# A change to a kernel

A Trainium2 kernel in raw Bass. Each change is traced through the code before it is run; then its result is given, and at the end why.

## The inputs

From the reference program:

~~~python
D_MODEL = 1024
BATCH = 1
SEQ = 512
DEPTH = 1
MIX_WIDTH = D_MODEL
CONV_CH = MIX_WIDTH // 2
RWKV_CH = MIX_WIDTH - CONV_CH
RWKV_HEAD = 64
RWKV_HEADS = RWKV_CH // RWKV_HEAD
CONV_WIDTH = 31
LORA_W = 64
LORA_A = 64
LORA_G = 128
RWKV_PROJ = 3 * RWKV_CH + LORA_W + LORA_A + LORA_G
IN_PROJ = 2 * CONV_CH + RWKV_PROJ
RWKV_SPLITS = [RWKV_CH, 2 * RWKV_CH, 3 * RWKV_CH, 3 * RWKV_CH + LORA_W, 3 * RWKV_CH + LORA_W + LORA_A]
PEER_HEADS = 8
PEER_NKEYS = 128
PEER_EXPERTS = PEER_NKEYS * PEER_NKEYS
PEER_DQ = 256
PEER_TOPK = 16
PEER_CHUNK = 128
RMS_EPS = 1e-6
LN_EPS = 1e-5
GN_EPS = 64e-5
F32 = jnp.float32
DEPTH_2 = 2
N_A = DEPTH_2 // 2
N_B = DEPTH_2 - N_A
DIFF_HEADS = 8
DIFF_HEAD_DIM = 64
DIFF_V_DIM = 2 * DIFF_HEAD_DIM
DIFF_QK_WIDTH = DIFF_HEADS * 2 * DIFF_HEAD_DIM
DIFF_V_WIDTH = DIFF_HEADS * DIFF_V_DIM
MLA_HEADS = 8
MLA_NOPE = 128
MLA_ROPE = 64
MLA_V = 128
Q_LORA = 384
KV_LORA = 256
D_FF = 4 * D_MODEL
ROPE_THETA = 10000.0
EPS = 1e-6
SUBLN_EPS = 1e-5
def setup_inputs(seed=0):
    out = dict(first_inputs(seed))
    for name, value in second_inputs(seed + 1).items():
        if name != "x":
            out[name + "_2"] = value
    return out
def setup_inputs(seed=0):
    import zlib
    import numpy as np
    out = dict(_drawn_inputs(seed))
    spreads = {}
    factors = {'norm_mix_g': 4.313,
     'conv_ln_w': 4.015,
     'conv_ln_b': 3.507,
     'rwkv_a0': 3.829,
     'rwkv_k_k': 2.708,
     'rwkv_k_a': 2.687,
     'rwkv_gn_w': 7.374,
     'rwkv_gn_b': 3.138,
     'norm_ffn_g': 8.0,
     'attn_norm_g_2': 3.04,
     'lambda_q2_2': 8.0,
     'lambda_k2_2': 6.97,
     'subln_g_2': 4.493,
     'kv_in_norm_g_2': 8.0,
     'kv_norm_g_2': 8.0,
     'q_norm_g_2': 8.0,
     'mlp_norm_g_2': 2.766,
     'final_norm_g_2': 8.018,
     'lambda_q1_2': 6.306,
     'lambda_k1_2': 3.106}
    for name, (base, spread) in spreads.items():
        noise = np.random.default_rng([zlib.crc32(name.encode()), seed]).standard_normal(out[name].shape)
        drawn = base * np.exp(spread * noise) if base else spread * noise
        out[name] = __import__('jax').numpy.asarray(drawn.astype(out[name].dtype))
    for name, factor in factors.items():
        out[name] = (out[name] * factor).astype(out[name].dtype)
    return out
~~~

## The kernel

This version passes the check below. Parts that the changes do not touch are left out, as marked.

~~~python
from contextlib import ExitStack
import itertools
import math
import numpy as np
import concourse.bass as bass
from concourse import mybir
F32 = mybir.dt.float32
F32R = mybir.dt.float32r
U32 = mybir.dt.uint32
ALU = mybir.AluOpType
ACT = mybir.ActivationFunctionType
AX = mybir.AxisListType.X
D, S_ = 1024, 512
WIN_ORDER = (2, 3, 0, 1, 10, 6, 7, 4, 5, 8, 9)
NEG = -1.0e30
NBANK = 8
# ... lines 17 to 21 left out
A_U = 5504
A_W0 = A_U + 8192
A_RAW = A_W0 + 8192
# ... lines 25 to 27 left out
A_GEL = A_G + 4096
# ... lines 29 to 67 left out
TILES = {"ada_w": (2048, 24, 8), "w_in": (2048, 11, 8), "w_out": (2048, 4, 8), "peer_w_q": (2048, 8, 8),
# ... lines 69 to 89 left out
    def tick(self, name, key=None, by=1):
        self.n[name] = self.n.get(name, 0) + by
        if key is not None:
            self.mark(name, key)
        return self.sem(name), by
    def mark(self, name, key):
        at = (name, key)
        assert not self.sure or self.value[at] == self.n[name], at
        self.value[at] = self.n[name]
    def at(self, name, key):
        return self.sem(name), self.value[(name, key)] if self.sure else 1
# ... lines 101 to 109 left out
        for i, key in enumerate(names):
# ... lines 111 to 116 left out
        for key in tail_keys(h):
# ... lines 118 to 121 left out
        up, down = f"w_up_{i}", f"w_down_{i}"
# ... lines 123 to 131 left out
    last, before = {4: None, 5: None, 6: None, 7: None}, {}
    keys = [k for k in plan if len(k) == 3]
    for key in keys:
# ... lines 135 to 139 left out
        slot = min(slots, key=lambda s: -1 if last[s] is None else plan[last[s]][0])
        before[key], last[slot] = last[slot], key
        plan[key] = plan[key][0:2] + (slot,)
    return before
class Net:
# ... lines 145 to 147 left out
        self.tick, self.mark, self.at, self.last = c.tick, c.mark, c.at, c.last
# ... lines 149 to 151 left out
        self.spot, self.turn = {}, 0
        self.used, self.emptied = {}, {}
        self.place_of, self.nbank, self.banks, self.freed = {}, 0, NBANK, [()] * NBANK
# ... lines 155 to 157 left out
        self.ps = ctx.enter_context(nc.psum_tensor("ps", [128, NBANK, 512], F32))
        m = plain("kept", 0, A_U)
        self.xT = fmat(m[:, 0:4096])
        self.const = m[:, 4096:4096 + NC1]
        at = 4096 + NC1
# ... lines 163 to 168 left out
        self.uh, self.ul = fmat(split("uh", A_U, 4096)[:, :]), fmat(split("ul", A_U + 4096, 4096)[:, :])
        self.wh, self.wl = [], []
# ... lines 171 to 183 left out
        self.gel = [scr[:, A_GEL - A_W2 + 512 * i:A_GEL - A_W2 + 512 * i + 512] for i in range(4)]
        self.A = [(self.uh[:, k, :], self.ul[:, k, :]) for k in range(8)]
        self.B = [(self.th[k // 4][:, k % 4, :], self.tl[k // 4][:, k % 4, :]) for k in range(8)]
        self.un = plain("un", A_U, A_U + 8192)[:, :]
        self.w01 = plain("w01", A_W0, A_W0 + 8192)[:, :]
    def C(self, name):
        a = CCOL[name]
        return self.const[:, a:a + 128] if a < NC1 else self.masks[:, a - NC1:a - NC1 + 128]
# ... lines 192 to 202 left out
        before, self.freed[b], self.place_of[tile] = self.freed[b], freed, b
# ... lines 204 to 216 left out
        width, slot = TILES[name][0], self.plan[key][1]
        before = self.before(key, 1)
# ... lines 219 to 223 left out
    def act_hi(self, e, key):
        n, slot, h = self.plan[key]
        width = TILES[key[0]][0]
        e.wait_ge(*self.at(f"raw{slot}", key))
        before = self.before(key, 2)
# ... lines 229 to 231 left out
    def pool_lo(self, e, key):
        n, slot, h = self.plan[key]
# ... lines 234 to 237 left out
    def parts(self, key, n):
        h, width = self.plan[key][2], TILES[key[0]][0]
        return tuple(a[:, 0:width].rearrange("p (k n) -> p k n", n=n) for a in (self.wh[h], self.wl[h]))
    @staticmethod
    def terms(wh, wl, xh, xl):
        return [(wh, xh), (wh, xl), (wl, xh)]
    def pe_gemm(self, e, name, chunks, x, ready, S, freed, first=None):
        width, n, nk = TILES[name]
        cw = width // nk
        for c in chunks:
            wh, wl = self.parts((name, c), cw)
# ... lines 249 to 264 left out
        b, before = self.bank(tile, freed)
# ... lines 266 to 276 left out
        b, before = self.bank(tile, freed)
# ... lines 278 to 285 left out
        b, before = self.bank(tile, freed)
# ... lines 287 to 303 left out
        at = []
# ... lines 305 to 324 left out
        b, before = self.bank(tile, freed)
        for f in before:
            e.wait_ge(*self.at(*f))
        for n, (w, ready) in enumerate(parts):
# ... lines 329 to 340 left out
        b, before = self.bank(tile, freed)
        for f in before:
            e.wait_ge(*self.at(*f))
        at = 0
        for w, ready in parts:
# ... lines 346 to 352 left out
        for row, ready in rows:
# ... lines 354 to 362 left out
        at = 0
        for first, n in spans:
# ... lines 365 to 394 left out
        S, D_ = "mix_act", "mix_dve"
# ... lines 396 to 431 left out
        S = "mix_pool"
# ... lines 433 to 447 left out
    def dve_mix(self, e):
        S, A_, P_ = "mix_dve", "mix_act", "mix_pe"
# ... lines 450 to 459 left out
        e.tensor_copy(r, self.bk("sums")[:, 0:4]).then_inc(*self.tick(S, "sums"))
# ... lines 461 to 492 left out
        for c in WIN_ORDER:
            for j in (2 * c, 2 * c + 1):
                if 4 <= j < 8:
                    continue
                ps = self.bk(("w_in", j))
# ... lines 498 to 506 left out
                dst = self.shifted(i)
# ... lines 508 to 516 left out
    def dve_conv(self, e, n, S):
        gated = fmat(self.half(9))
        for i, sh in self.conv_todo[:n]:
            acc = self.ps[:, 4 + i, sh:]
# ... lines 521 to 528 left out
    def pe_mix(self, e):
        S, D_ = "mix_pe", "mix_dve"
# ... lines 531 to 541 left out
        parts = [(self.half(places[n]), [(made, ("made", n))]) for n, made in ((1, "mix_pool"), (4, "mix_pool"), (7, D_))]
# ... lines 543 to 548 left out
    def pe_prep(self, e):
        S, A_, D_ = "prep_pe", "prep_act", "prep_dve"
        lo, sq = fmat(self.half(6)[:, 0:1024]), fmat(self.half(18))
        R = [self.half(17)[:, 0:512], self.half(17)[:, 512:1024]]
        def row(*chunks):
            parts = []
            for c in chunks:
                slot = self.plan[("ada_w", c)][1]
# ... lines 557 to 573 left out
        parts = [(self.half(i), [("mix_pool", ("made", 8 + n))]) for n, i in enumerate((1, 2, 3, 7, 5))]
# ... lines 575 to 596 left out
    def act_prep(self, e):
        S, D_, P_ = "prep_act", "prep_dve", "prep_pe"
        h = self.half
        k_, lo, g, conv = fmat(h(10)), fmat(h(6)[:, 0:1024]), fmat(h(5)), fmat(h(8))
# ... lines 601 to 630 left out
        S = "prep_pool"
# ... lines 632 to 636 left out
        S, A_, P_ = "prep_dve", "prep_act", "prep_pe"
# ... lines 638 to 732 left out
    def pe_four(self, e, tile, pairs, ready, freed):
        b, before = self.bank(tile, freed)
        for f in list(before) + list(ready):
            e.wait_ge(*self.at(*f))
        for q in range(4):
            terms = pairs(q)
# ... lines 739 to 741 left out
    def pe_invert(self, e, g):
        D_, A_, G_ = "chunk_dve", "chunk_act", "chunk_pool"
# ... lines 744 to 756 left out
        for name, src, ready in (("TB", Bb, []), ("TK", KM, [(A_, (g, "KM"))]), ("TV", VW, [(G_, (g, "VW"))])):
# ... lines 758 to 767 left out
        for lv in (2, 4, 8, 16, 32):
# ... lines 769 to 776 left out
            for cc in range(2):
                ready = [(A_, (g, "W", lv, cc))]
# ... lines 779 to 787 left out
        S, P_ = "chunk_act", "chunk_pe"
# ... lines 789 to 795 left out
        for name, src, dst in (("Bb", h(2), Bb), ("KM", h(3), KM)):
# ... lines 797 to 803 left out
        for name, dst in (("TB", TB), ("TK", TK), ("TV", TV)):
# ... lines 805 to 818 left out
        S, P_, D_ = "chunk_pool", "chunk_pe", "chunk_dve"
# ... lines 820 to 842 left out
        S, P_ = "chunk_dve", "chunk_pe"
# ... lines 844 to 852 left out
        for name, src, dst in (("Ab", h(1), Ab), ("Rb", h(0), Rb)):
# ... lines 854 to 897 left out
    def pe_run(self, e, g):
        D_, A_ = "chunk_dve", "chunk_act"
        Ab, Rb, TB, TK, TV, XT, NT, RBT, RKT = self.sets[g % 2]
        m4, ident = self.m4, self.C("ident")
        for cc in range(2):
# ... lines 903 to 905 left out
            ready = [state, (A_, (g, "TV", 1)), (D_, (g, "RBT", 1))]
# ... lines 907 to 924 left out
        S, P_ = "chunk_act", "chunk_pe"
# ... lines 926 to 939 left out
        S, P_ = "chunk_dve", "chunk_pe"
# ... lines 941 to 973 left out
        S = "chunk_pe"
# ... lines 975 to 982 left out
        S = "chunk_pool"
# ... lines 984 to 991 left out
        S = "chunk_dve"
# ... lines 993 to 999 left out
        S, D_ = "chunk_pe", "chunk_dve"
        conv, x2 = fmat(self.half(8)), self.shared[5]
        b, before = self.bank("cmean", (D_, "cmean"))
# ... lines 1003 to 1017 left out
        S, D_ = "chunk_act", "chunk_dve"
# ... lines 1019 to 1037 left out
        S, P_, A_ = "chunk_dve", "chunk_pe", "chunk_act"
# ... lines 1039 to 1075 left out
    def pe_out(self, e):
        S, D_, A_ = "out_pe", "out_dve", "out_act"
# ... lines 1078 to 1087 left out
        def ready(k):
            return (D_, ("ul", k))
# ... lines 1090 to 1092 left out
        S, D_, P_ = "out_act", "out_dve", "out_pe"
# ... lines 1094 to 1118 left out
        S, A_, P_ = "out_dve", "out_act", "out_pe"
# ... lines 1120 to 1159 left out
    def act_before_norm(self, e, j, S, D_, x_done, dst=None, gain=None, second=None, ready=()):
# ... lines 1161 to 1178 left out
    def dve_before_norm(self, e, j, S, A_, dst=None, gain=None, two=False):
# ... lines 1180 to 1184 left out
            e.tensor_tensor(g[0], g[0], g[1] if two else g[1 + j % 2], ALU.add).then_inc(*self.tick(S, ("acc", j)))
        if dst is not None:
            hi, lo = dst[j]
# ... lines 1188 to 1224 left out
        self.sums = [un[:, 6144 + 1024 * i:7168 + 1024 * i] for i in range(2)]
# ... lines 1226 to 1273 left out
    def pe_peer(self, e):
        S, D_, A_ = "peer_pe", "peer_dve", "peer_act"
        first = self.pe_choose(e, 0)
# ... lines 1277 to 1284 left out
        for tt in range(4):
            for half in range(2):
# ... lines 1287 to 1289 left out
                for k in range(4):
                    c = self.ps[:, b, 128 * k:128 * k + 128]
                    hi, lo = self.A[4 * half + k]
# ... lines 1293 to 1302 left out
    def act_peer(self, e):
        S, D_, P_ = "peer_act", "peer_dve", "peer_pe"
        first = self.act_choose(e, 0)
# ... lines 1306 to 1331 left out
        S = "peer_pool"
# ... lines 1333 to 1338 left out
    def dve_peer(self, e):
        S, A_, P_ = "peer_dve", "peer_act", "peer_pe"
        first = self.dve_choose(e, 0)
# ... lines 1342 to 1371 left out
        S, D_, A_ = "peer_pe", "peer_dve", "peer_act"
# ... lines 1373 to 1398 left out
        S, P_, D_ = "peer_act", "peer_pe", "peer_dve"
# ... lines 1400 to 1418 left out
    def dve_top16(self, e, rows, S):
        for half in range(2):
            parts = [(s_, v_[:, 8 * half:8 * half + 8], i_[:, 8 * half:8 * half + 8]) for s_, v_, i_ in rows]
# ... lines 1422 to 1432 left out
        S, P_, A_ = "peer_dve", "peer_pe", "peer_act"
# ... lines 1434 to 1465 left out
        for src, side, dst in ((a_u, 0, self.i1), (b_u, 1, self.i2)):
# ... lines 1467 to 1488 left out
        S = "peer_pool"
        lows = [k for k in self.keys if len(k) == 3]
        at = 0
# ... lines 1492 to 1511 left out
        for key in lows[at:]:
# ... lines 1513 to 1516 left out
        S, D_, A_ = "peer_pe", "peer_dve", "peer_act"
# ... lines 1518 to 1535 left out
        S = "peer_pe"
# ... lines 1537 to 1547 left out
        S, D_, P_ = "peer_act", "peer_dve", "peer_pe"
# ... lines 1549 to 1572 left out
        S, c, k = "peer_act", slice(n % 128, n % 128 + 1), n % 128
# ... lines 1574 to 1590 left out
    def dve_rows(self, e):
        S, A_, P_ = "peer_dve", "peer_act", "peer_pe"
        for n in range(-1, 512 + LAG):
            if n + 1 < 512:
                self.dve_dot(e, n + 1)
            if 0 <= n < 512 and self.both_add(n):
                v, w, acc = self.rows[self.row_of(n)][:, 1536:2048], self.weight[:, n % 128:n % 128 + 1], self.ps[:, 7, :]
# ... lines 1598 to 1600 left out
                    e.tensor_scalar(acc, v, w, None, ALU.mult).then_inc(*self.tick(S, ("acc", n)))
# ... lines 1602 to 1610 left out
        S, r = "peer_dve", self.row_of(n)
# ... lines 1612 to 1629 left out
    def tail_tiles(self):
# ... lines 1631 to 1645 left out
        un, ring, gel = A_U, A_RAW, A_GEL
        halves = []
        B, A = (cols(split(f"ts{i}", a, 4096), 256) for i, a in enumerate((t, u)))
# ... lines 1649 to 1678 left out
    def slot(self, tile, freed):
        b, before = self.bank(tile, freed)
        return self.ps[:, b, :], before
    def bh(self, tile, n=256):
        return self.ps[:, self.place_of.get(tile, 0), 0:n]
    def act_ahead(self, e, name, c, h):
        done = self.plan[(name, c, h)][0]
# ... lines 1686 to 1729 stand in the diff
        return self.small[:, 176 + i:177 + i]
    def tail_spread(self, e, H, tile, S, D_, freed):
        o, before = self.slot((S, tile), freed)
        for f in before:
            e.wait_ge(*self.at(*f))
        for i in range(2):
            e.wait_ge(*self.at(D_, (tile, i)))
            ins = e.matmul(o[:, 128 * i:128 * i + 128], self.C("ones"), H.diag[:, 128 * i:128 * i + 128],
# ... lines 1738 to 1743 left out
    def tail_act_norm(self, e, H, j, S, D_, x_done, dst=None, gain=None, second=None, ready=()):
# ... lines 1745 to 1749 left out
        if dst is not None:
            e.activation(dst[j][0], x, ACT.Identity, bias=0.0, scale=gain(j)).then_inc(*self.tick(S, ("hi", j)))
        if second is None:
            if j >= 3:
                e.wait_ge(*self.at(D_, ("acc", j - 2)))
            e.activation(g[1 + j % 2] if j else g[0], x, ACT.Square, bias=0.0, scale=1.0).then_inc(*self.tick(S, ("square", j)))
            return
        if j >= 2:
            e.wait_ge(*self.at(D_, ("acc", j - 1)))
        e.activation(g[1] if j else g[0], x, ACT.Square, bias=0.0, scale=1.0).then_inc(*self.tick(S, ("square", j)))
        if j >= 2:
            e.wait_ge(*self.at(D_, ("acc2", j - 1)))
# ... lines 1762 to 1767 stand in the diff
                e.wait_ge(*self.at(S, ("acc", j - 1)))
            e.tensor_tensor(g[0], g[0], g[1] if two else g[1 + j % 2], ALU.add).then_inc(*self.tick(S, ("acc", j)))
            if two:
                e.wait_ge(*self.at(A_, ("square2", j)))
# ... lines 1772 to 1796 stand in the diff
        e.reciprocal(r, r).then_inc(*self.tick(S, "rstd"))
        for _ in range(2):
            e.wait_ge(*self.last(S))
            e.tensor_tensor(r2, r2, r, ALU.mult).then_inc(*self.tick(S))
        e.wait_ge(*self.last(S))
        e.tensor_scalar(r2, r2, 1.0 / D, 1e-6, ALU.mult, ALU.add).then_inc(*self.tick(S, "ms2"))
        e.wait_ge(*self.at(A_, "root2"))
        e.reciprocal(r2, r2).then_inc(*self.tick(S))
        e.wait_ge(*self.last(S))
        e.tensor_tensor(both, r, r2, ALU.mult).then_inc(*self.tick(S, "both"))
    def gain(self, name, off=0):
        return lambda j: self.V(name, off + j)
# ... lines 1809 to 1812 left out
        S, D_ = f"join{H.h}_act", f"join{H.h}_dve"
# ... lines 1814 to 1819 left out
        S, A_, tt = f"join{H.h}_dve", f"join{H.h}_act", 2 * H.h + 1
# ... lines 1821 to 1848 left out
        o, before = self.slot((S, "turn", n), (A_, ("turn", n)))
# ... lines 1850 to 1859 left out
        o, before = self.slot((S, "meet", n), freed)
# ... lines 1861 to 1868 left out
    def pe_values(self, e, H, name, x, S, freed):
        width, n, nk = TILES[name]
        cw, per = width // nk, 2 if name == "w_v" else 1
        for c in range(n // per):
# ... lines 1873 to 1878 left out
            for part in range(per):
                key = (name, per * c + part, H.h)
                wh, wl = self.parts(key, cw)
                e.wait_ge(*self.at("lo", key))
                for tt in range(2):
                    s = slice(128 * tt, 128 * tt + 128)
                    for k in range(nk):
                        hi, lo = x(nk * part + k)
# ... lines 1887 to 1893 left out
    def pe_rope(self, e, S, key, x, ready, D_):
        o, before = self.slot((S, "rope", key), (D_, ("turned", key)))
        for f in before:
            e.wait_ge(*self.at(*f))
        e.wait_ge(*self.at(*ready))
        e.matmul(o[:, 0:256], self.C("rot"), x, start=True, stop=True).then_inc(*self.tick(S, ("rope", key)))
    def dve_rope(self, e, S, P_, key, x, tmp, rc, rsin):
        e.wait_ge(*self.at(P_, ("rope", key)))
        e.wait_ge(*self.last(S))
        e.tensor_tensor(tmp, self.bh((P_, "rope", key)), rsin, ALU.mult).then_inc(*self.tick(S, ("turned", key)))
        e.tensor_tensor(x, x, rc, ALU.mult).then_inc(*self.tick(S))
        e.wait_ge(*self.last(S))
        e.tensor_tensor(x, x, tmp, ALU.add).then_inc(*self.tick(S, ("roped", key)))
    @staticmethod
    def head_tile(H, j):
        return H.q[:, j, :] if j < 8 else H.k[:, j - 8, :]
    def pe_diff(self, e, H):
        h = H.h
        S, D_, A_ = f"diff{h}_pe", f"diff{h}_dve", f"diff{h}_act"
        before = f"join{h}_dve"
        if h == 0:
            o, freed = self.slot("lambda", (A_, "lambda"))
            for f in freed:
                e.wait_ge(*self.at(*f))
            e.wait_ge(*self.at(D_, "lambda"))
            e.matmul(o[:, 0:2], self.C("ones"), self.small[:, 100:102], start=True,
# ... lines 1920 to 1933 stand in the diff
            w, qs = 128 * (qb + 1), self.queries(H, qb)
            own = 256 * h
            for c in range(2):
                p = slice(64 * c, 64 * c + 64)
                o, freed = self.slot((S, "score", n, c), (A_, ("exp", n, c)))
# ... lines 1939 to 1949 left out
        def turn(n, hh, qb):
# ... lines 1951 to 1958 left out
        yield from self.attention(H, scores, self.nothing, turn, meet)
        yield 2
        for pair in range(4):
# ... lines 1962 to 1968 stand in the diff
        if h == 0:
            lp = small[:, 100:102]
            e.wait_ge(*self.at(P_, "lambda"))
            e.activation(lp, self.bh("lambda", 2), ACT.Exp, bias=0.0, scale=1.0).then_inc(*self.tick(S, "lambda"))
        for j in range(16):
            if j == 0:
                for name, at, st in (("root", "ms", small[:, 200:202]), ("root2", "ms2", small[:, 240:242])):
                    e.wait_ge(*self.at(D_, at))
                    e.activation(st, st, ACT.Sqrt, bias=0.0, scale=1.0).then_inc(*self.tick(S, name))
            e.wait_ge(*self.at(P_, ("w_qk", j)))
# ... lines 1979 to 1981 left out
            e.copy(self.head_tile(H, j), self.bh((P_, "w_qk", j))).then_inc(*self.tick(S, ("qk", j)))
# ... lines 1983 to 1998 left out
        def scores(n, hh, qb):
            w, ee = 128 * (qb + 1), H.E[n % 4]
            for c in range(2):
# ... lines 2002 to 2004 left out
                if n >= 4 and c == 0:
                    e.wait_ge(*self.at(P_, ("turn", n - 4)))
# ... lines 2007 to 2009 left out
        def turn(n, hh, qb):
# ... lines 2011 to 2013 left out
        def meet(n, hh, qb):
            e.wait_ge(*self.at(P_, ("meet", n)))
            e.copy(H.o[:, hh, self.queries(H, qb)], self.bh((P_, "meet", n), 128)).then_inc(*self.tick(S, ("o", n)))
            if qb % 2:
                e.wait_ge(*self.last(S))
                e.activation(H.q[:, hh, :], H.o[:, hh, :], ACT.Square, bias=0.0, scale=1.0).then_inc(*self.tick(S, ("sq", hh)))
# ... lines 2020 to 2026 stand in the diff
        yield from self.act_residual(e, H, S, D_, P_, "w_o_a", self.gain("mlp_norm_g_2"))
    def act_residual(self, e, H, S, D_, P_, name, gain):
        for j in range(8):
            e.wait_ge(*self.at(P_, (name, j)))
            if H.h == 0 and j == 0:
                for kept in ("st_ka", "st_va") if name == "w_o_a" else ("st_kna", "st_vma", "st_kra"):
# ... lines 2033 to 2036 left out
    def dve_residual(self, e, H, S, A_, P_, name, gain):
        self.mark(S, "before")
        for j in range(8):
            x = self.xT[:, j, H.hs]
            e.wait_ge(*self.at(P_, (name, j)))
            e.tensor_tensor(x, x, self.bh((P_, name, j)), ALU.add).then_inc(*self.tick(S, ("x", j)))
# ... lines 2043 to 2046 left out
    def dve_diff(self, e, H):
        h, small = H.h, self.small
        S, A_, P_ = f"diff{h}_dve", f"diff{h}_act", f"diff{h}_pe"
        lp, nl, sg8 = small[:, 100:102], small[:, 102:103], small[:, 103:104]
        if h == 0:
# ... lines 2052 to 2056 left out
            e.tensor_tensor(nl, lp[:, 1:2], lp[:, 0:1], ALU.subtract).then_inc(*self.tick(S))
            e.wait_ge(*self.last(S))
            e.tensor_scalar(nl, nl, -0.2, None, ALU.add).then_inc(*self.tick(S))
        for j in range(16):
            if j == 0:
                self.dve_two_norms(e, H, S, A_, P_)
            if j == 1:
                e.wait_ge(*self.last(S))
                self.tail_diagonals(e, H, small[:, 244:246], "both", S)
                e.wait_ge(*self.at("ld_rope", h))
                e.wait_ge(*self.at(P_, "both"))
                e.tensor_tensor(H.rc, H.rc, self.bh((P_, "both")), ALU.mult).then_inc(*self.tick(S))
                e.tensor_tensor(H.rsin, H.rsin, self.bh((P_, "both")), ALU.mult).then_inc(*self.tick(S, "tables"))
                self.tail_diagonals(e, H, small[:, 200:202], "rstd1", S)
                e.wait_ge(*self.at(P_, "rstd1"))
                for i in range(8):
                    e.scalar_tensor_tensor(out=self.xT[:, i, H.hs], in0=self.xT[:, i, H.hs], scalar=self.V("final_g", i),
                                           in1=self.bh((P_, "rstd1")), op0=ALU.mult,
                                           op1=ALU.mult).then_inc(*self.tick(S, "x" if i == 7 else None))
            if j:
                self.dve_rope(e, S, P_, j - 1, self.head_tile(H, j - 1), H.tmps[(j - 1) % 4], H.rc, H.rsin)
            yield 1
        self.dve_rope(e, S, P_, 15, self.head_tile(H, 15), H.tmps[3], H.rc, H.rsin)
        for c in range(4):
            yield 1
            e.wait_ge(*self.at(P_, ("w_v", c, 0)))
            e.tensor_scalar(H.v[:, 0, 256 * c:256 * c + 256], self.bh((P_, "w_v", c, 0)), small[:, 244:245], None,
                            ALU.mult).then_inc(*self.tick(S, ("w_v", c, 0)))
            yield 1
        def scores(n, hh, qb):
            w = 128 * (qb + 1)
            for c in range(2):
                st = small[:, 104 + 8 * (n % 4) + 4 * c:108 + 8 * (n % 4) + 4 * c]
                e.wait_ge(*self.at(P_, ("score", n, c)))
                e.tensor_reduce(st[:, 0:1], self.bh((P_, "score", n, c), w), AX, ALU.max).then_inc(*self.tick(S))
# ... lines 2092 to 2117 left out
        def low(hh):
            e.wait_ge(*self.at(A_, ("uh", hh)))
            e.tensor_tensor(H.A[hh][1], H.o[:, hh, :], H.A[hh][0].bitcast(F32),
                            ALU.subtract).then_inc(*self.tick(S, ("ul", hh)))
# ... lines 2122 to 2134 left out
    def mlp_of(self, H, i):
        st, before = f"mlp{i}{H.h}", ("diff", "mla")[i] + f"{H.h}_dve"
        return st, before, f"w_up_{i}", f"w_down_{i}", (H.B, self.gain("kv_in_norm_g_2")) if i == 0 else (None, None)
    def pe_mlp(self, e, H, i):
        st, before, up, down, _ = self.mlp_of(H, i)
        S, D_, A_ = st + "_pe", st + "_dve", st + "_act"
# ... lines 2141 to 2163 stand in the diff
                key = (down, 4 * g + j // 2, H.h)
                wh, wl = self.parts(key, 256)
                if j % 2 == 0:
                    e.wait_ge(*self.at("lo", key))
                o, freed = self.slot((S, "v", g, j), (D_, ("x", g, j)))
# ... lines 2169 to 2178 left out
    def act_mlp(self, e, H, i):
        st, before, up, down, (dst, gain) = self.mlp_of(H, i)
        S, D_, P_ = st + "_act", st + "_dve", st + "_pe"
        for what, g in self.turns():
            s2 = g % 2
            if what == "values":
                for j in range(8):
                    if g == 7:
                        self.tail_act_norm(e, H, j, S, D_, (D_, ("x", g, j)), dst, gain, None,
                                           [(P_, ("s", g, 3)), (D_, ("hidden", g, 3))])
                    if j % 2 and j > 1:
                        self.act_ahead(e, down, 4 * g + j // 2 - 1, H.h)
                    yield 0.5
                if g == 7:
                    self.act_ahead(e, down, 4 * g + 3, H.h)
# ... lines 2194 to 2200 stand in the diff
                    e.activation(x, x, ACT.Square, bias=0.0, scale=1.0).then_inc(*self.tick(S))
                    e.wait_ge(*self.last(S))
                    if g >= 2:
                        e.wait_ge(*self.at(P_, ("v", g - 2, 7)))
                    e.copy(H.A[4 * s2 + u][0], x).then_inc(*self.tick(S, ("hi", g, u)))
                self.act_ahead(e, up, 4 * g + t, H.h)
                yield 1
    def dve_mlp(self, e, H, i):
        st, before, up, down, (dst, gain) = self.mlp_of(H, i)
        S, A_, P_ = st + "_dve", st + "_act", st + "_pe"
        def positive(g, t):
            x = self.bh((P_, "s", g, t))
            e.wait_ge(*self.at(P_, ("s", g, t)))
            e.scalar_tensor_tensor(out=x, in0=x, scalar=0.0, in1=H.rs, op0=ALU.max,
                                   op1=ALU.mult).then_inc(*self.tick(S, ("ready", g, t)))
        def low(g, t):
            x, (hi, lo) = self.bh((P_, "s", g, t)), H.A[4 * (g % 2) + t]
            e.wait_ge(*self.at(A_, ("hi", g, t)))
            e.tensor_tensor(lo, x, hi.bitcast(F32), ALU.subtract).then_inc(*self.tick(S, ("hidden", g, t)))
        for what, g in self.turns():
# ... lines 2221 to 2239 left out
            for j in range(8):
# ... lines 2241 to 2246 left out
                e.tensor_tensor(x, x, self.bh((P_, "v", g, j)), ALU.add).then_inc(*self.tick(S, ("x", g, j)))
                if g == 7 and j:
                    self.tail_dve_norm(e, H, j - 1, S, A_, dst, gain)
                yield 0.5
        self.tail_dve_norm(e, H, 7, S, A_, dst, gain)
    def pe_mla(self, e, H):
        h = H.h
# ... lines 2254 to 2277 stand in the diff
        yield 1
        def scores(n, hh, qb):
            w, qs, own = 128 * (qb + 1), self.queries(H, qb), 256 * h
            o, freed = self.slot((S, "score", n), (A_, ("exp", n)))
            for f in freed:
                e.wait_ge(*self.at(*f))
            if n == 0:
                e.wait_ge(*self.at(D_, ("roped", 3)))
                e.wait_ge(*self.at(A_, ("qn", 7)))
# ... lines 2287 to 2294 left out
            e.matmul(o[:, 128 * qb:w], self.C("ident"), self.C("causal"), start=False,
                     stop=True).then_inc(*self.tick(S, ("score", n)))
        def turn(n, hh, qb):
            self.pe_turn(e, S, n, qb, H.mE[n % 4], A_, D_)
        def meet(n, hh, qb):
            if n == 0 and h:
                e.wait_ge(*self.at("ld_vma", 0))
# ... lines 2302 to 2308 stand in the diff
        def norm(tile, n, dim):
            for i in range(n):
# ... lines 2311 to 2317 stand in the diff
                e.copy(H.A[i][0], H.gel[i]).then_inc(*self.tick(S, (tile, "uh", i)))
            yield 1
        for c in range(3):
            e.wait_ge(*self.at(P_, ("w_dkv", c)))
# ... lines 2322 to 2328 stand in the diff
        g2 = self.gain("attn_norm_g_2", 8)
        for j in range(8):
            e.activation(H.B[j][0], self.xT[:, j, H.hs], ACT.Identity, bias=0.0,
                         scale=g2(j)).then_inc(*self.tick(S, ("next", j)))
        for j in range(8):
            e.wait_ge(*self.at(P_, ("ukv_k", j)))
            if j % 2:
                e.copy(H.kn[:, j, :], self.bh((P_, "ukv_k", j))).then_inc(*self.tick(S, ("kn", j)))
# ... lines 2337 to 2339 left out
        for c in range(2):
            e.wait_ge(*self.at(P_, ("ukv_v", c, 1)))
            e.copy(H.vm[:, 1, 512 * c:512 * c + 512], self.bh((P_, "ukv_v", c, 1), 512)).then_inc(*self.tick(S, ("ukv_v", c, 1)))
# ... lines 2343 to 2375 left out
        def turn(n, hh, qb):
# ... lines 2377 to 2385 left out
    def dve_mla(self, e, H):
        h, small, cc, rms = H.h, self.small, H.cc, H.gel[3]
        S, A_, P_ = f"mla{h}_dve", f"mla{h}_act", f"mla{h}_pe"
        def norm(tile, n, gain):
# ... lines 2390 to 2394 left out
            r = self.bh((P_, tile, "sums"))
            e.wait_ge(*self.at(A_, (tile, "root")))
            e.reciprocal(r, r).then_inc(*self.tick(S))
            for i in range(n + 1):
# ... lines 2399 to 2402 left out
                if i:
                    hi, lo = H.A[i - 1]
                    e.wait_ge(*self.at(A_, (tile, "uh", i - 1)))
                    e.tensor_tensor(lo, H.gel[i - 1], hi.bitcast(F32), ALU.subtract).then_inc(*self.tick(S, (tile, "ul", i - 1)))
# ... lines 2407 to 2425 left out
        for j in range(8):
            hi, lo = H.B[j]
# ... lines 2428 to 2457 left out
        def scores(n, hh, qb):
            w, st = 128 * (qb + 1), small[:, 104 + 4 * (n % 4):108 + 4 * (n % 4)]
            e.wait_ge(*self.at(P_, ("score", n)))
            e.tensor_reduce(st[:, 0:1], self.bh((P_, "score", n), w), AX, ALU.max).then_inc(*self.tick(S))
# ... lines 2462 to 2469 left out
        def meet(n, hh, qb):
            hi, lo = H.A[hh]
            qs = self.queries(H, qb)
            e.wait_ge(*self.at(A_, ("put", n)))
            e.tensor_tensor(lo[:, qs], self.bh((P_, "meet", n), 128), hi[:, qs].bitcast(F32),
                            ALU.subtract).then_inc(*self.tick(S, ("put", n)))
        yield from self.attention(H, scores, softmaxed, self.nothing, meet)
# ... lines 2477 to 2488 stand in the diff
        yield 2
        r = self.bh((P_, "sums"))
        e.wait_ge(*self.at(f"final{H.h}_act", "root"))
# ... lines 2492 to 2499 left out
    def sp_final(self, e, H, out):
        xo = out.rearrange("(k p) n -> p k n", p=128)
        for i in range(8):
            e.wait_ge(*self.at(f"final{H.h}_dve", ("y", i)))
            e.dma_start(xo[:, i, H.hs], H.gel[i % 4]).then_inc(*self.tick(f"out{i % 4}", (H.h, i), 16))
# ... lines 2505 to 2527 left out
    def sp_tail(self, e, H, out):
        h, d = H.h, self.d
        rope = d["rope"].rearrange("p (c n) -> p c n", n=512)
        first = [k for k in self.keys if len(k) == 3 and k[2] == h]
# ... lines 2532 to 2679 left out
~~~

## The check

Each version is built for the chip and then run in the instruction-level simulator with its race detector on. The run must end, and the outputs must be finite and agree with the reference within bounds. A version can fail by a data race, a semaphore race, a deadlock, NaN or inf, wrong values, a read of memory that it has not written, or a refusal by the build. The simulator fills memory that was never written with NaN and refuses most reads of bytes that still belong to an earlier tile.

## Change 1, to the kernel above

~~~diff
--- before.py
+++ after.py
@@ -1686,44 +1686,45 @@
         while self.ahead < len(self.keys) and self.plan[self.split_before[self.keys[self.ahead]]][0] <= done:
             self.act_hi(e, self.keys[self.ahead])
             self.ahead += 1
-    def tail_gemm(self, e, H, name, x, ready, S, freed, each=None):
+    def tail_gemm(self, e, H, name, x, ready, S, freed, each=None, first=1):
         width, n, nk = TILES[name]
         cw = width // nk
-        for c in range(n):
-            key = (name, c, H.h)
-            wh, wl = self.parts(key, cw)
-            e.wait_ge(*self.at("lo", key))
-            for j in range(c * (cw // 128), (c + 1) * (cw // 128)):
-                s = slice(128 * j - c * cw, 128 * j - c * cw + 128)
+        per = cw // 128
+        for j0 in [0] + list(range(first, n * per)):
+            tiles = range(first) if j0 == 0 else (j0,)
+            outs = []
+            for j in tiles:
+                key = (name, j // per, H.h)
+                wh, wl = self.parts(key, cw)
+                if j % per == 0:
+                    e.wait_ge(*self.at("lo", key))
                 o, before = self.slot((S, name, j), freed(j))
                 for f in before:
                     e.wait_ge(*self.at(*f))
-                for k in range(nk):
-                    if ready is not None and j == 0:
-                        e.wait_ge(*self.at(*ready(k)))
+                outs.append((j, o, wh, wl, slice(128 * (j % per), 128 * (j % per) + 128)))
+            for k in range(nk):
+                if ready is not None and j0 == 0:
+                    e.wait_ge(*self.at(*ready(k)))
+                for j, o, wh, wl, s in outs:
                     for i, (l, r) in enumerate(self.terms(wh[:, k, s], wl[:, k, s], *x(k))):
                         ins = e.matmul(o[:, 0:256], l, r, start=k == 0 and i == 0, stop=k == nk - 1 and i == 2)
-                ins.then_inc(*self.tick(S, (name, j)))
+                    if k == nk - 1:
+                        ins.then_inc(*self.tick(S, (name, j)))
+            for j in tiles:
+                key = (name, j // per, H.h)
                 self.used[key] = (S, (name, j))
                 if each is not None:
                     each(j)
                 yield nk / 8
-            self.spot[key] = self.turn
-    def tail_sums(self, e, acc, tile, S, freed):
-        o, before = self.slot(tile, freed)
-        for f in before:
-            e.wait_ge(*self.at(*f))
-        for i in range(2):
-            ins = e.matmul(o[:, i:i + 1], acc[:, 128 * i:128 * i + 128], self.C("ones")[:, 0:1], start=True,
-                           stop=True)
-        ins.then_inc(*self.tick(S, tile))
+                self.spot[key] = self.turn
     def tail_spread_sums(self, e, acc, tile, S, at, freed):
         o, before = self.slot(tile, freed)
         for f in before:
             e.wait_ge(*self.at(*f))
         e.matmul(o[:, 0:acc.shape[1]], self.C("ones"), acc, start=True, stop=True).then_inc(*self.tick(S, at))
-    def act_root(self, e, tile, P_, at, S, root, dim, eps, dst=None, n=256):
-        x = self.bh(tile, n)
+    def beside_tile(self, tile):
+        return self.ps[:, self.place_of.get(tile, 0), 256:512]
+    def act_root(self, e, x, P_, at, S, root, dim, eps, dst=None):
         e.wait_ge(*self.at(P_, at))
         e.activation(x if dst is None else dst, x, ACT.Sqrt, bias=self.eps(eps), scale=1.0 / dim).then_inc(*self.tick(S, root))
     def eps(self, i):
@@ -1762,6 +1763,11 @@
         e.activation(g[3] if j else g[2], x, ACT.Square, bias=0.0, scale=second(j)).then_inc(*self.tick(S, ("square2", j)))
     def tail_dve_norm(self, e, H, j, S, A_, dst=None, gain=None, two=False):
         g = H.gel
+        if dst is not None:
+            hi, lo = dst[j]
+            e.wait_ge(*self.at(A_, ("hi", j)))
+            e.scalar_tensor_tensor(out=lo, in0=self.xT[:, j, H.hs], scalar=gain(j), in1=hi.bitcast(F32), op0=ALU.mult,
+                                   op1=ALU.subtract).then_inc(*self.tick(S, ("lo", j)))
         if j:
             e.wait_ge(*self.at(A_, ("square", j)))
             if j > 1:
@@ -1772,25 +1778,21 @@
                 if j > 1:
                     e.wait_ge(*self.at(S, ("acc2", j - 1)))
                 e.tensor_tensor(g[2], g[2], g[3], ALU.add).then_inc(*self.tick(S, ("acc2", j)))
-        if dst is not None:
-            hi, lo = dst[j]
-            e.wait_ge(*self.at(A_, ("hi", j)))
-            e.scalar_tensor_tensor(out=lo, in0=self.xT[:, j, H.hs], scalar=gain(j), in1=hi.bitcast(F32), op0=ALU.mult,
-                                   op1=ALU.subtract).then_inc(*self.tick(S, ("lo", j)))
-    def pe_norm_sums(self, e, H, S, freed, before):
+    def pe_sums_beside(self, e, H, S, tile, before):
         e.wait_ge(*self.at(before, ("acc", 7)))
-        self.tail_spread_sums(e, H.gel[0], (S, "sums"), S, "sums", freed)
-    def pe_two_sums(self, e, H, S, D_, before):
-        e.wait_ge(*self.at(before, ("acc", 7)))
-        self.tail_sums(e, H.gel[0], (S, "sums"), S, (D_, "sums"))
-        e.wait_ge(*self.at(before, ("acc2", 7)))
-        self.tail_sums(e, H.gel[2], (S, "sums2"), S, (D_, "sums2"))
+        e.matmul(self.beside_tile(tile), self.C("ones"), H.gel[0], start=True, stop=True).then_inc(*self.tick(S, "sums"))
+    def pe_two_sums(self, e, H, S, before):
+        for acc, j, at, g in (("acc", 1, "sums", H.gel[0]), ("acc2", 2, "sums2", H.gel[2])):
+            o = self.beside_tile((S, "w_qk", j))
+            e.wait_ge(*self.at(before, (acc, 7)))
+            for i in range(2):
+                ins = e.matmul(o[:, i:i + 1], g[:, 128 * i:128 * i + 128], self.C("ones")[:, 0:1], start=True, stop=True)
+            ins.then_inc(*self.tick(S, at))
     def dve_two_norms(self, e, H, S, A_, P_):
         r, r2, both = self.small[:, 200:202], self.small[:, 240:242], self.small[:, 244:246]
-        e.wait_ge(*self.at(P_, (P_, "sums")))
-        e.tensor_copy(r, self.bh((P_, "sums"), 2)).then_inc(*self.tick(S, "sums"))
-        e.wait_ge(*self.at(P_, (P_, "sums2")))
-        e.tensor_copy(r2, self.bh((P_, "sums2"), 2)).then_inc(*self.tick(S, "sums2"))
+        for j, at, to in ((1, "sums", r), (2, "sums2", r2)):
+            e.wait_ge(*self.at(P_, at))
+            e.tensor_copy(to, self.beside_tile((P_, "w_qk", j))[:, 0:2]).then_inc(*self.tick(S, at))
         e.wait_ge(*self.last(S))
         e.tensor_scalar(r, r, 1.0 / D, 1e-6, ALU.mult, ALU.add).then_inc(*self.tick(S, "ms"))
         e.wait_ge(*self.at(A_, "root"))
@@ -1920,14 +1922,14 @@
                      stop=True).then_inc(*self.tick(S, "lambda"))
         def each(j):
             if j == 0:
-                self.pe_two_sums(e, H, S, D_, before)
-            if j == 1:
+                self.pe_two_sums(e, H, S, before)
+            if j == 3:
                 self.tail_spread(e, H, "both", S, D_, (D_, "tables"))
                 self.tail_spread(e, H, "rstd1", S, D_, (D_, "x"))
-            if j:
-                self.pe_rope(e, S, j - 1, self.head_tile(H, j - 1), (A_, ("qk", j - 1)), D_)
+            for i in range(3) if j == 3 else (j - 1,) if j > 3 else ():
+                self.pe_rope(e, S, i, self.head_tile(H, i), (A_, ("qk", i)), D_)
         yield from self.tail_gemm(e, H, "w_qk", lambda k: H.A[k], lambda k: (before, ("lo", k)), S,
-                                  lambda j: (A_, ("qk", j)), each)
+                                  lambda j: (A_, ("qk", j)), each, 3)
         self.pe_rope(e, S, 15, self.head_tile(H, 15), (A_, ("qk", 15)), D_)
         yield from self.pe_values(e, H, "w_v", lambda k: H.A[k], S, lambda tile: (A_ if tile[2] else D_, tile))
         def scores(n, hh, qb):
@@ -1962,7 +1964,8 @@
             e.wait_ge(*self.at(A_, ("sq", 2 * pair + 1)))
             sq = H.q[:, 2 * pair:2 * pair + 2, :].rearrange("p k n -> p (k n)")
             self.tail_spread_sums(e, sq, (S, "sub", pair), S, ("sub", pair), (D_, ("o", 2 * pair + 1)))
-        yield from self.tail_gemm(e, H, "w_o_a", lambda k: H.A[k], lambda k: (D_, ("ul", k)), S, lambda j: (D_, ("x", j)))
+        yield from self.tail_gemm(e, H, "w_o_a", lambda k: H.A[k], lambda k: (D_, ("ul", k)), S, lambda j: (D_, ("x", j)),
+                                  None, 3)
     def act_diff(self, e, H):
         h, small = H.h, self.small
         S, D_, P_ = f"diff{h}_act", f"diff{h}_dve", f"diff{h}_pe"
@@ -2020,7 +2023,7 @@
         yield from self.attention(H, scores, self.nothing, turn, meet)
         yield 2
         for pair in range(4):
-            self.act_root(e, (P_, "sub", pair), P_, ("sub", pair), S, ("sub", pair), 128, 1, None, 512)
+            self.act_root(e, self.bh((P_, "sub", pair), 512), P_, ("sub", pair), S, ("sub", pair), 128, 1)
         for hh in range(8):
             e.wait_ge(*self.at(D_, ("o", hh)))
             e.copy(H.A[hh][0], H.o[:, hh, :]).then_inc(*self.tick(S, ("uh", hh)))
@@ -2141,23 +2144,30 @@
         for what, g in self.turns():
             s2 = g % 2
             if what == "scores":
-                for t in range(4):
-                    key = (up, 4 * g + t, H.h)
-                    wh, wl = self.parts(key, 128)
-                    e.wait_ge(*self.at("lo", key))
-                    o, freed = self.slot((S, "s", g, t), (D_, ("hidden", g, t)))
-                    for f in freed:
-                        e.wait_ge(*self.at(*f))
+                for tiles in ((0, 1, 2), (3,)) if g == 0 else ((0,), (1,), (2,), (3,)):
+                    outs = []
+                    for t in tiles:
+                        key = (up, 4 * g + t, H.h)
+                        wh, wl = self.parts(key, 128)
+                        e.wait_ge(*self.at("lo", key))
+                        o, freed = self.slot((S, "s", g, t), (D_, ("hidden", g, t)))
+                        for f in freed:
+                            e.wait_ge(*self.at(*f))
+                        outs.append((t, o, wh, wl))
                     for k in range(8):
-                        if g == 0 and t == 0:
+                        if g == 0 and tiles[0] == 0:
                             e.wait_ge(*self.at(before, ("lo", k)))
-                        for n, (l, r) in enumerate(self.terms(wh[:, k, :], wl[:, k, :], *H.B[k])):
-                            ins = e.matmul(o[:, 0:256], l, r, start=k == 0 and n == 0, stop=k == 7 and n == 2)
-                    ins.then_inc(*self.tick(S, ("s", g, t)))
-                    if g == 0 and t == 0:
-                        self.pe_norm_sums(e, H, S, (A_, "root"), before)
-                    self.used[key], self.spot[key] = (S, ("s", g, t)), self.turn
-                    yield 1
+                        for t, o, wh, wl in outs:
+                            for n, (l, r) in enumerate(self.terms(wh[:, k, :], wl[:, k, :], *H.B[k])):
+                                ins = e.matmul(o[:, 0:256], l, r, start=k == 0 and n == 0, stop=k == 7 and n == 2)
+                            if k == 7:
+                                ins.then_inc(*self.tick(S, ("s", g, t)))
+                    if g == 0 and tiles[0] == 0:
+                        self.pe_sums_beside(e, H, S, (S, "s", 0, 2), before)
+                    for t in tiles:
+                        key = (up, 4 * g + t, H.h)
+                        self.used[key], self.spot[key] = (S, ("s", g, t)), self.turn
+                        yield 1
                 continue
             e.wait_ge(*self.at(D_, ("hidden", g, 3)))
             for j in range(8):
@@ -2194,7 +2204,7 @@
                 continue
             for t in range(4):
                 if g == 0 and t == 0:
-                    self.act_root(e, (P_, "sums"), P_, "sums", S, "root", D, 0, H.rs)
+                    self.act_root(e, self.beside_tile((P_, "s", 0, 2)), P_, "sums", S, "root", D, 0, H.rs)
                 for u in () if g == 0 and t == 0 else (0, 1) if g == 0 and t == 1 else (t,):
                     x = self.bh((P_, "s", g, u))
                     e.wait_ge(*self.at(D_, ("ready", g, u)))
@@ -2254,24 +2264,24 @@
         S, D_, A_ = f"mla{h}_pe", f"mla{h}_dve", f"mla{h}_act"
         before = f"mlp0{h}_dve"
         def each(j):
-            if j == 0:
-                self.pe_norm_sums(e, H, S, (A_, "root"), before)
+            if j == 2:
+                self.pe_sums_beside(e, H, S, (S, "w_dkv", 2), before)
         def norm(tile, last_y):
             e.wait_ge(*self.at(D_, (tile, "sq")))
             self.tail_spread_sums(e, H.gel[0], (S, tile, "sums"), S, (tile, "sums"), (D_, (tile, "y", last_y)))
             yield 1
             yield 1
         yield from self.tail_gemm(e, H, "w_dkv", lambda k: H.B[k], lambda k: (before, ("lo", k)), S,
-                                  lambda j: (D_, ("w_dkv", j)), each)
+                                  lambda j: (D_, ("w_dkv", j)), each, 3)
         self.pe_rope(e, S, "k", H.kpe, (D_, ("w_dkv", 2)), D_)
         yield from norm("kv", 1)
         yield from self.tail_gemm(e, H, "ukv_k", lambda k: H.A[k], lambda k: (D_, ("kv", "ul", k)), S,
-                                  lambda j: (A_ if j % 2 else D_, ("kn", j)))
+                                  lambda j: (A_ if j % 2 else D_, ("kn", j)), None, 3)
         yield from self.pe_values(e, H, "ukv_v", lambda k: H.A[k], S, lambda tile: (A_ if tile[2] else D_, tile))
         yield from self.tail_gemm(e, H, "w_dq", lambda k: H.B[k], lambda k: (D_, ("next", k)), S, lambda j: (D_, ("w_dq", j)))
         yield from norm("q", 2)
         yield from self.tail_gemm(e, H, "uq_n", lambda k: H.A[k], lambda k: (D_, ("q", "ul", k)), S,
-                                  lambda j: (A_ if j % 2 else D_, ("qn", j)))
+                                  lambda j: (A_ if j % 2 else D_, ("qn", j)), None, 3)
         yield from self.tail_gemm(e, H, "uq_r", lambda k: H.A[k], None, S, lambda j: (A_, ("qr", j)))
         for j in range(4):
             self.pe_rope(e, S, j, H.qr[:, j, :], (A_, ("qr", j)), D_)
@@ -2302,7 +2312,7 @@
             self.pe_meet(e, H, S, n, hh, qb, self.vmA, H.vm, H.maT[n % 4], A_, (D_, ("put", n)))
         yield from self.attention(H, scores, self.nothing, turn, meet)
         yield from self.tail_gemm(e, H, "w_o_b", lambda k: H.A[k], lambda k: (D_, ("put", 2 * k + 1)), S,
-                                  lambda j: (D_, ("x", j)))
+                                  lambda j: (D_, ("x", j)), None, 3)
     def act_mla(self, e, H):
         h, small = H.h, self.small
         S, D_, P_ = f"mla{h}_act", f"mla{h}_dve", f"mla{h}_pe"
@@ -2311,7 +2321,7 @@
                 e.wait_ge(*self.at(D_, ("w_dkv" if tile == "kv" else "w_dq", 2)))
                 e.activation(H.gel[1 + i % 2] if i else H.gel[0], H.cc[:, i, :], ACT.Square, bias=0.0,
                              scale=1.0).then_inc(*self.tick(S, (tile, "sq", i)))
-            self.act_root(e, (P_, tile, "sums"), P_, (tile, "sums"), S, (tile, "root"), dim, 0)
+            self.act_root(e, self.bh((P_, tile, "sums")), P_, (tile, "sums"), S, (tile, "root"), dim, 0)
             yield 1
             for i in range(n):
                 e.wait_ge(*self.at(D_, (tile, "y", i)))
@@ -2322,7 +2332,7 @@
             if c == 0 and h == 0:
                 e.wait_ge(*self.at("st_ka", 0))
             if c == 0:
-                self.act_root(e, (P_, "sums"), P_, "sums", S, "root", D, 0, H.gel[3])
+                self.act_root(e, self.beside_tile((P_, "w_dkv", 2)), P_, "sums", S, "root", D, 0, H.gel[3])
             self.act_ahead(e, "w_dkv", c, h)
             yield 1
         yield from norm("kv", 2, 256)
@@ -2477,12 +2487,13 @@
         yield from self.dve_residual(e, H, S, A_, P_, "w_o_b", self.gain("mlp_norm_g_2", 8))
     def pe_final(self, e, H):
         S, D_ = f"final{H.h}_pe", f"final{H.h}_dve"
-        self.pe_norm_sums(e, H, S, (D_, ("y", 7)), f"mlp1{H.h}_dve")
+        e.wait_ge(*self.at(f"mlp1{H.h}_dve", ("acc", 7)))
+        self.tail_spread_sums(e, H.gel[0], (S, "sums"), S, "sums", (D_, ("y", 7)))
         yield 2
         yield 2
     def act_final(self, e, H):
         P_ = f"final{H.h}_pe"
-        self.act_root(e, (P_, "sums"), P_, "sums", f"final{H.h}_act", "root", D, 0)
+        self.act_root(e, self.bh((P_, "sums")), P_, "sums", f"final{H.h}_act", "root", D, 0)
         yield 4
     def dve_final(self, e, H):
         S, P_ = f"final{H.h}_dve", f"final{H.h}_pe"
~~~

### Trace

1. The diff in order:
   - `tail_gemm` gains `first`; the first `first` output tiles hold separate banks and run k-outer.
   - `tail_sums` goes; `beside_tile` gives columns 256:512 of a named tile's bank; `act_root` takes an operand.
   - `tail_dve_norm` emits `lo` before `acc`.
   - `pe_sums_beside` and a rewritten `pe_two_sums` put sums in half-banks; `dve_two_norms` reads them there.
   - `pe_diff`: sums at j=0, spreads and ropes 0 to 2 at j=3, `first`=3. `w_o_a` gets 3.
   - `pe_mlp`: tiles 0,1,2 of g=0 together, sums beside tile 2.
   - `pe_mla`: sums at j=2 beside `w_dkv` 2; `first`=3 for `w_dkv`, `ukv_k`, `uq_n`, `w_o_b`.
   - `pe_final` inlines its wait; the `act_root` callers follow.

2. `for j0 in [0] + list(range(first, n * per))`, with `first`=3 and 16 tiles, gives 0,3,4,...,15. At 0, tiles are 0,1,2; at 3, only 3; at 15, only 15. Does every tile appear once? Yes. With the default 1 the list is 0,1,2,..., as in the old code. With three tiles (`w_dkv`), `range(3,3)` is empty.

3. Does k-outer order mix accumulations? Each tile has its own `slot`, hence its own bank while live; `start=k == 0 and i == 0` clears bits in that bank only. The Trainium skill's PSUM page says a starting matmul clears the whole 2 KiB bank on the quadrants that it writes, so three open groups would break in one bank, but here there are three. `ins` is the last matmul of the tile at k = nk-1 and i = 2, and `then_inc` sits inside the j loop, so each tile counts once, in order 0,1,2.

4. Weight keys: `j // per` and `128 * (j % per)` equal the old `128 * j - c * cw`. `if j % per == 0` waits for `lo` before each chunk's first use: for per=2, j=0 and j=2 in the first group. `used[key]` ends on the chunk's last tile, as before. Can the first group need a chunk whose split slot waits for chunk 0 of the same group? With per=1 three keys must be resident together. The split positions start as four (`{4: None, 5: None, 6: None, 7: None}`), but the choice of `slots` per key is left out. Three fit into four if the other half's keys do not lie between; the printed lines do not show a cycle.

5. `beside_tile((S, "s", 0, 2))` in `pe_mlp`. Written by a matmul with `start=True` in columns 256:512, after tile 2's last matmul on the same queue. It clears the bank's bits, but tile 2 has stopped accumulating and its data stay. Could DVE read tile 2 meanwhile, a bank collision? `positive` multiplies by `H.rs`; ACT writes `H.rs` in `act_root` only after waiting for `sums`. So DVE's read of the bank follows the PE write. ACT's root read is likewise before `ready`, and the bank is freed by `("hidden", 0, 2)`, which follows both. Closed.

6. `pe_two_sums` at `each(0)`: tiles 1 and 2 are already issued, so the banks exist in `place_of`. `sums` goes to bank of tile 1, `sums2` to that of tile 2. DVE reads the first after `sums` while PE may write the second: different banks. ACT's copies of `w_qk` 1 and 2 come after j=0, where ACT waits for `ms` and `ms2`; DVE ticks those only after both copies (`self.last(S)`). No two engines meet in one bank, and `("qk", 1)`, which frees it, follows the sums read. Closed. Only columns 0:2 are written and only 0:2 read.

7. `pe_mla`: sums beside `w_dkv` 2. Its DVE consumer is in left-out lines, but `rms = H.gel[3]` comes from this root, so scaling `w_dkv` 2 should follow it. The tile index 2 exists, since all three are in the first group. ACT waits `sums` before reading.

8. `tail_dve_norm` order: `lo` j waits for ACT `hi` j; ACT emits `hi` before `square` j, so DVE reaches `acc` j afterwards. ACT at j=3 waits for `acc` 1, which DVE issued after `lo` 1. No cycle. The readers of `lo` keep their marks; `acc` 7 is now the last tick, and PE waits for it separately before the sums.

9. Queue order. In `pe_diff`, "both" moves from the second turn to the fourth, while DVE at its second turn waits for P_ "both". Between lie two or three turns of the other half on PE. Would they need DVE work that is queued behind that wait? If the other half is in the MLP, `values` waits for `hidden` of an earlier phase, and bank releases reach about eight tiles back: w_qk 0..2 take three, about four to six MLP tiles follow, then w_qk 3 and "both" reuse banks freed by `qk`. "rstd1" may reuse an early tile of the other half, which DVE releases before the blocked turn. It is tight, but no cycle follows.

10. In `pe_mla`, sums come at `each(2)`, two yields after the group, while ACT waits for them at c=0. If PE work of the other half's MLP fills those two turns, it takes two to four banks; with three for `w_dkv` that is at most seven, if all eight banks rotate. Six or more slots there would reach `w_dkv` 0's bank, freed only after the root, and would hang. The interleaving driver is left out, so this remains a possibility only.

11. Operands: `act_root` reads PSUM on ACT into PSUM or SBUF, float32, legal. The matmul output [128,256] fits a bank at byte offset 1024. `pe_final` keeps its wait on `acc` 7 and its own slot. Every printed `act_root` caller passes an access pattern.

12. Weighing: no race or wrong value follows from the printed lines. The riskiest new access is the sums matmul in a bank with a finished tile, closed by the consumers' dependence on the root. The remaining danger is a hang through the delayed "both" and `w_dkv` sums, possible but not shown. The forecast is a pass, with deadlock as the main alternative.

Verdict before the run: it passes the check (chance of passing: 60 in 100).

### Result

The version deadlocked.

~~~text
DeadlockException: Deadlock detected!
simulate(): machine quiescent with 8 timeline(s) still parked — deadlock:
  Core 0: PE waits for ACT, ACT waits for DVE, DVE waits for PE.
  Core 0: PE is stuck at I-4339 (EventSemaphore, just before kernel.py:1901): s_diff0_act (Sem137) is 5 and must be >= 6. ACT I-18186 (TensorCopy, kernel.py:1985) would add 1, but comes 4 instructions after I-18179, where ACT is stuck; 117 more instructions would add to it.
  Core 0: ACT is stuck at I-18179 (Activation, kernel.py:1575): s_peer_dve (Sem129) is 870 and must be >= 871. DVE I-25966 (TensorScalarPtr, kernel.py:1621) would add 1, but comes 5 instructions after I-25958, where DVE is stuck; 502 more instructions would add to it.
  Core 0: DVE is stuck at I-25958 (EventSemaphore, just before kernel.py:1905): s_diff0_pe (Sem135) is 9 and must be >= 10. PE I-4340 (Matmult, kernel.py:1901) would add 1, but comes 1 instruction after I-4339, where PE is stuck; 119 more instructions would add to it.
  Core 0: PL is stuck at I-32175 (TensorTensor, kernel.py:236): s_hi (Sem166) is 29 and must be >= 30. ACT I-18189 (TensorCopy, kernel.py:231) would add 1, but comes 6 instructions after I-18179, where ACT is stuck; 361 more instructions would add to it.
  Core 0: SP is stuck at I-34245 (DMACopy, kernel.py:223): s_lo (Sem110) is 29 and must be >= 30. PL I-32175 (TensorTensor, kernel.py:236) would add 1, but PL is stuck at it; 361 more instructions would add to it.
~~~

## Trying a fix

PE's count in `s_diff0_pe` is lambda 1, `w_qk` 0 to 2 gives 4, the two sums 6, `w_qk` 3 gives 7, the spreads 9, so 10 is rope 0, for which DVE waits in its turn 1. ACT's count is lambda, two roots, then `("qk", 2)` at 6. Rope 0 reads only `qk` 0, so the wait for 6 is likely its bank's release: four rotating banks would give it `w_qk` 2's. ACT reaches that copy only after peer work waiting for `s_peer_dve` 871, queued behind DVE's rope. The `if j == 3` placement set this off; under that rotation rope 1 would likewise need `qk` 3. The repair tried here is to issue spreads and ropes in DVE's turns, ahead of `w_qk` 3. The `w_dkv` sums at `j == 2` lag ACT's wait in the same way.

~~~diff
--- before.py
+++ after.py
@@ -1924,9 +1924,9 @@
             if j == 0:
                 self.pe_two_sums(e, H, S, before)
-            if j == 3:
+            if j == 1:
                 self.tail_spread(e, H, "both", S, D_, (D_, "tables"))
                 self.tail_spread(e, H, "rstd1", S, D_, (D_, "x"))
-            for i in range(3) if j == 3 else (j - 1,) if j > 3 else ():
-                self.pe_rope(e, S, i, self.head_tile(H, i), (A_, ("qk", i)), D_)
+            if j:
+                self.pe_rope(e, S, j - 1, self.head_tile(H, j - 1), (A_, ("qk", j - 1)), D_)
         yield from self.tail_gemm(e, H, "w_qk", lambda k: H.A[k], lambda k: (before, ("lo", k)), S,
                                   lambda j: (A_, ("qk", j)), each, 3)
@@ -2265,5 +2265,5 @@
         before = f"mlp0{h}_dve"
         def each(j):
-            if j == 2:
+            if j == 0:
                 self.pe_sums_beside(e, H, S, (S, "w_dkv", 2), before)
         def norm(tile, last_y):
~~~

With four banks, turn 1 gives "both" lambda's bank, "rstd1" that of `w_qk` 0 and rope 0 that of `w_qk` 1; the last needs ACT at 5, which the message shows reached. Rope 1 then needs `("qk", 2)` in DVE's turn 2, the same distance. The `w_dkv` sums still follow tile 2, issued in the first group. The left-out interleaving could break that equal distance, or another group of three could hang later; a pass is more likely. Chance of passing: 71 in 100.

The patched version passed the check.

The run confirms the printed cycle is gone; it was not run on a chip. The patch cures it, keeping the grouped tiles and half-bank sums but giving up the delay of spreads and ropes behind `w_qk` 3. "ahead of `w_qk` 3" is false for rope 2, which `each(3)` issues after that tile. Four banks and an equal distance between turns were guesses at left-out lines. The `w_dkv` hunk was not tested alone.

## Why change 1 failed

The rule that decides the case is that each engine runs its queue in order: a producer may be moved later only if nothing that it needs stands behind the consumer's wait. It follows from the printed waits, and a reused bank adds such a need, through `for f in before`. Before the change, `each(1)` issued the spreads and rope 0, beside DVE's own `if j == 1`.

On a chip the same circular waits would hang: the Trainium skill's hang page lists an unsatisfiable set of semaphore waits as a cause.

The trace in hindsight. Step 9 reached the right place and asked the right question: whether work is "queued behind that wait". It then closed it with "tight, but no cycle follows".

It examined only the case of the other half's MLP as the interleaved work, and took it that bank releases "reach about eight tiles back". For half 0 the neighbour was the peer loop. The printed `dve_rows` keeps its accumulator in `self.ps[:, 7, :]`, and `self.banks` is a field that merely starts at `NBANK`. The PE and ACT counts fit a reuse distance of four, which remains likely only, since the rotation is left out.

The step also followed only the two spreads, not the ropes. Setting PE's `if j == 3` beside DVE's `if j:` would have shown the mismatch for rope 0.

In step 8, "`acc` 7 is now the last tick" holds only with one norm: with `two`, `("acc2", 7)` comes after it. This is harmless, since `pe_two_sums` waits for both.

Step 10's possible hang at the `w_dkv` sums was not shown: the failing run stopped earlier, in `pe_diff`, and the patched version issues those sums at `j == 0`.

To carry over. When a change delays one engine's producing turn in an interleaved schedule, check that the consumer's turn moves with it. Otherwise, follow what its in-order queue holds back, including the releases of reused PSUM banks.
